# A change to a kernel

A Trainium2 kernel in raw Bass. Each change is traced through the code before it is run; then its result is given, and at the end why.

## The inputs

From the reference program:

~~~python
D_MODEL = 1024
BATCH = 1
SEQ = 1024
DEPTH = 1
DEC_BATCH = 1
DEC_SEQ = 32
PAST_LEN = 2048
CHUNK = 64
D_MIX = D_MODEL
D_MLSTM = D_MIX // 2
N_MLSTM_HEADS = 4
DH = D_MLSTM // N_MLSTM_HEADS
D_POOL = D_MIX - D_MLSTM
POOL_WINDOWS = (2, 4, 8, 16)
N_POOL_GROUPS = len(POOL_WINDOWS)
D_POOL_GROUP = D_POOL // N_POOL_GROUPS
POOL_STATE = max(POOL_WINDOWS) - 1
D_IN = 4 * D_MLSTM + 2 * N_MLSTM_HEADS + D_POOL
N_EXPERT_GROUPS = 4
EXPERTS_PER_GROUP = 4
N_EXPERTS = N_EXPERT_GROUPS * EXPERTS_PER_GROUP
TOP_K_INNER = 2
D_EXPERT = 512
EPS = 1e-6
M_INIT = -1e30
kernel_name = "hymba_mlstm_multipool_hiermoe_stream_step"
_drawn_inputs = setup_inputs
def setup_inputs(seed: int = 0) -> dict:
    key = jax.random.key(seed)
    ks = jax.random.split(key, 24)
    f32 = jnp.float32
    H = N_MLSTM_HEADS
    def nrm(k, shape, scale):
        return jax.random.normal(k, shape, f32) * scale
    b_gates = jnp.concatenate([nrm(ks[8], (DEPTH, H), 0.1),
                               jnp.linspace(3.0, 6.0, H, dtype=f32)[None, :] + nrm(ks[9], (DEPTH, H), 0.1)], axis=-1)
    return {
        'x_prompt': nrm(ks[0], (BATCH, SEQ, D_MODEL), 1.0),
        'x_sample': nrm(ks[1], (DEC_BATCH, DEC_SEQ, D_MODEL), 1.0),
        'state_mlstm_C': nrm(ks[2], (DEPTH, DEC_BATCH, H, DH, DH), 0.05),
        'state_mlstm_n': nrm(ks[3], (DEPTH, DEC_BATCH, H, DH), 0.05),
        'state_mlstm_m': nrm(ks[4], (DEPTH, DEC_BATCH, H), 1.0),
        'cache_pool': nrm(ks[5], (DEPTH, DEC_BATCH, POOL_STATE, D_POOL), 1.0),
        'norm1_g': 1.0 + nrm(ks[6], (DEPTH, D_MODEL), 0.02),
        'w_in': nrm(ks[7], (DEPTH, D_MODEL, D_IN), D_MODEL ** -0.5),
        'b_gates': b_gates,
        'mh_norm_g': 1.0 + nrm(ks[10], (DEPTH, D_MLSTM), 0.02),
        'pool_w': nrm(ks[11], (DEPTH, N_POOL_GROUPS, D_POOL_GROUP, D_POOL_GROUP), D_POOL_GROUP ** -0.5),
        'pool_scale': 1.0 + nrm(ks[12], (DEPTH, D_POOL), 0.1),
        'w_out': nrm(ks[13], (DEPTH, D_MIX, D_MODEL), D_MIX ** -0.5),
        'norm2_g': 1.0 + nrm(ks[14], (DEPTH, D_MODEL), 0.02),
        'w_router_group': nrm(ks[15], (DEPTH, D_MODEL, N_EXPERT_GROUPS), D_MODEL ** -0.5),
        'b_router_group': nrm(ks[16], (DEPTH, N_EXPERT_GROUPS), 0.01),
        'w_router_expert': nrm(ks[17], (DEPTH, D_MODEL, N_EXPERTS), D_MODEL ** -0.5),
        'b_router_expert': nrm(ks[18], (DEPTH, N_EXPERTS), 0.01),
        'w_gate': nrm(ks[19], (DEPTH, N_EXPERTS, D_MODEL, D_EXPERT), D_MODEL ** -0.5),
        'w_up': nrm(ks[20], (DEPTH, N_EXPERTS, D_MODEL, D_EXPERT), D_MODEL ** -0.5),
        'w_down': nrm(ks[21], (DEPTH, N_EXPERTS, D_EXPERT, D_MODEL), D_EXPERT ** -0.5),
        'norm_f_g': 1.0 + nrm(ks[22], (D_MODEL,), 0.02),
    }
def setup_inputs(seed=0):
    import zlib
    import numpy as np
    out = dict(_drawn_inputs(seed))
    spreads = {}
    factors = {'mh_norm_g': 3.517,
     'b_router_group': 5.02,
     'b_router_expert': 25.015,
     'norm_f_g': 8.017,
     'norm2_g': 3.296}
    for name, (base, spread) in spreads.items():
        noise = np.random.default_rng([zlib.crc32(name.encode()), seed]).standard_normal(out[name].shape)
        drawn = base * np.exp(spread * noise) if base else spread * noise
        out[name] = jnp.asarray(drawn.astype(out[name].dtype))
    for name, factor in factors.items():
        out[name] = (out[name] * factor).astype(out[name].dtype)
    return out
~~~

## The kernel

This version passes the check below. Parts that the changes do not touch are left out, as marked.

~~~python
import concourse.bass as bass
from concourse import mybir
from contextlib import ExitStack
def hymba_step(nc, x_prompt, x_sample, state_C, state_n, state_m, cache_pool, norm1_g, w_in, b_gates,
               mh_norm_g, pool_w, pool_scale, w_out, norm2_g, w_rg, b_rg, w_re, b_re,
               w_gate, w_up, w_down, norm_f_g,
               y_prompt, y_sample, C_prompt, n_prompt, m_prompt, pool_prompt,
               C_sample, n_sample, m_sample, pool_sample):
    F32, I32, U32 = mybir.dt.float32, mybir.dt.int32, mybir.dt.uint32
    ALU, ACT, AX = mybir.AluOpType, mybir.ActivationFunctionType, mybir.AxisListType
    P = 128
    D = x_prompt.shape[2]
# ... lines 13 to 18 left out
    NE, FE = w_gate.shape[1], w_gate.shape[3]
# ... lines 20 to 23 left out
    KD = D // P
    KF = FE // P
    NT = SEQ // P + 1
    LAST = NT - 1
# ... lines 28 to 35 left out
    NP, RP, NQ = 5, 30, 4
    BLOCK = NP * RP
    PIECE = D // NQ
    MAXB = -(-TOK // BLOCK)
    CAP = MAXB * BLOCK
    SLOTS = ((BLOCK, 1), (BLOCK, 1), (P, 5), (136, 2), (140, 2))
    NS = sum(n for _, n in SLOTS)
# ... lines 43 to 48 stand in the diff
    TABLE = -(-(NE * CAP + 32 * NP) // P) * P
    NR = EG + NE
    YB = (5, 6)
    YS = 7
    ZP = PIECE + 4
    FAR = 8192.0
    assert FAR > NQ * (TOK + 1)
    GB = (2, 3, 4, 0)
    KH, FH = KD // 2, KF // 2
    ids_d = nc.dram_tensor("ids_d", [TABLE, 2], F32).ap()
    h2_d = nc.dram_tensor("h2_d", [TOK + 1, D], F32).ap()
    ab_d = nc.dram_tensor("ab_d", [2, H, P], F32).ap()
    z_d = nc.dram_tensor("z_d", [TOK + 1, NQ * ZP], F32).ap()
    z_q = z_d.rearrange("t (q d) -> (t q) d", q=NQ)
    ctx = ExitStack()
    with ctx:
        def sb(name, shape, dt=F32):
            return ctx.enter_context(nc.sbuf_tensor(name, shape, dt))
# ... lines 67 to 72 left out
        wd = win[:, 2 * KD * FE:2 * KD * FE + KF * D].rearrange("p (k d) -> p k d", k=KF)
        wout = sb("wout", [P, KD, D])
        xbuf = sb("xbuf", [P, 4, D])
# ... lines 76 to 91 left out
        mixT = sb("mixT", [P, KD, P])
# ... lines 93 to 102 left out
        iof = sb("iof", [P, 64])
        ioi = lgT[:, 0:64].bitcast(I32)
        tokid = sb("tokid", [P, NT], I32)
        ent = sb("ent", [P, 2, NT, 2])
# ... lines 107 to 113 stand in the diff
        psc = sb("psc", [P, NG])
        bgt = sb("bgt", [P, 2 * H])
        brt = sb("brt", [P, NR])
        mhg = sb("mhg", [P, DM])
# ... lines 118 to 135 left out
        rt = sb("rt", [P, 160])
# ... lines 137 to 139 left out
        fs = sb("fs", [P, 5, NT + 2])
        units = sb("units", [P, 3, 2])
# ... lines 142 to 156 left out
        tab = sA[0:1, :, :].rearrange("p h t -> p (h t)")[:, 0:(NB + 1 - FX) * NE].rearrange("p (j e) -> p j e", e=NE)
# ... lines 158 to 161 left out
        tabf = kwf[0:1, 320:320 + 3 * (NB + 1)]
        picks = sig[:, 0, 0:NT * NE].rearrange("p (t e) -> p t e", t=NT)
        tabi = sb("tabi", [1, 2 * (NB + 1) + 3], I32)
        off = 2 * KD * FE + KF * D
        xg = wout[:, 0:2, :].rearrange("p a b -> p (a b)")[:, 0:NP * PIECE].rearrange("p (a d) -> p a d", a=NP)
        xgT = wout[:, 2:4, :].rearrange("p a b -> p (a b)")[:, 0:KD * NP * 32].rearrange(
            "p (k i a) -> p k i a", k=KD, a=NP)
        xgN = wout[:, 2:4, :].rearrange("p a b -> p (a b)")[:, 0:KD * NP * 32].rearrange("p (k n) -> p k n", k=KD)
        hid = win[:, off:off + KF * BLOCK].rearrange("p (k n) -> p k n", k=KF)
        off += KF * BLOCK
        sgl = win[:, off:off + 2 * BLOCK].rearrange("p (k n) -> p k n", k=2)
        off += 2 * BLOCK
        xgS = win[:, off:off + KD * NP * 32].rearrange("p (k a i) -> p k a i", k=KD, a=NP)
        assert off + KD * NP * 32 <= 15 * D
        PICKED = (LAST - 1, LAST)
        xp = [win[:, (15 + i) * D:(16 + i) * D].rearrange("p (k f) -> p k f", k=KD) for i in range(2)]
        xg1 = win[:, 17 * D:17 * D + NP * PIECE].rearrange("p (a d) -> p a d", a=NP)
        pick = [win[:, 19 * D + i * BLOCK:19 * D + (i + 1) * BLOCK].rearrange("p (a i) -> p a i", a=NP) for i in range(2)]
# ... lines 180 to 185 stand in the diff
        scrap = hT[:, :, :].rearrange("p k t -> p (k t)")
        scrap4 = h2T[:, :, :].rearrange("p k t -> p (k t)")
        few = mixT[:, :, :].rearrange("p k t -> p (k t)")
        tok = few[:, 0:4].rearrange("p (a n) -> p a n", n=2)
        ug, gi, u, gap, out_of_range, us, ub = (few[:, 4 + 2 * n:6 + 2 * n] for n in range(7))
        gi = gi.bitcast(I32)
        zi = few[:, 18:20].bitcast(I32)
# ... lines 193 to 200 stand in the diff
        x_in = [sem(f"x_in{i}") for i in range(4)]
        names = ["win_v", "win_o", "win_q", "win_k", "win_gu", "wout_in", "g1_in", "ident_ready", "small_in", "late_in", "ids_zeroed", "h2_filled",
                 "consts", "pool_step", "act_step", "dve_step",
                 "rs0", "xn_ready", "xT_done", "hT_ready", "v_done", "v_ready", "o_done", "eo_ready",
# ... lines 205 to 214 left out
        S = {n: sem(n) for n in names}
        gathered = sem("gathered")
        first = [sem(f"first{c}") for c in range(NP)]
        tok_in, gi_ready, base_in, idx_ready = sem("tok_in"), sem("gi_ready"), sem("base_in"), sem("idx_ready")
        took, y_read, z_main, z_over = sem("took"), sem("y_read"), sem("z_main"), sem("z_over")
        squared, summed, fs0, out_ready = sem("squared"), sem("summed"), sem("fs0"), sem("out_ready")
        out_main, out_over, seen_zeroed, nf_in = sem("out_main"), sem("out_over"), sem("seen_zeroed"), sem("nf_in")
# ... lines 222 to 229 left out
        dn_done = sem("dn_done")
# ... lines 231 to 254 left out
        def after(eng, name, count):
            eng.wait_ge(S[name], count)
# ... lines 257 to 259 left out
        def _(sp):
            def load_x(t):
                src = x_prompt[0, START[t]:START[t] + P, :] if t != DECP else x_sample[0, :, :]
                sp.dma_start(xbuf[0:ROWS[t], t % 4, :], src).then_inc(x_in[t % 4], 16)
# ... lines 264 to 270 left out
            def small(dst, src):
                sp.dma_start(dst, src, allow_slow_non_contiguous=True).then_inc(S["small_in"], 16)
# ... lines 273 to 279 left out
            def late(dst, src):
                sp.dma_start(dst, src, allow_slow_non_contiguous=True).then_inc(S["late_in"], 16)
# ... lines 282 to 291 left out
            sp.dma_start(ids_d.rearrange("(p n) a -> p n a", p=P), empty[:, :, :]).then_inc(S["ids_zeroed"], 16)
            sp.dma_start(h2_d[TOK, :].rearrange("(p n) -> p n", p=P), wr[:, 0, NR:NR + D // P]).then_inc(S["ids_zeroed"], 16)
            sp.dma_start(z_d[TOK, 0:D].rearrange("(p n) -> p n", p=P), wr[:, 0, NR:NR + D // P]).then_inc(S["ids_zeroed"], 16)
            sp.dma_start(z_d[TOK, D:NQ * ZP].rearrange("(p n) -> p n", n=D // P), wr[0:2, 0, NR:NR + D // P]).then_inc(S["ids_zeroed"], 16)
            load_x(3)
            def load_gate_up(e, half):
                for n, (dst, src) in enumerate(((wg, w_gate), (wu, w_up))):
                    sp.dma_start(dst[:, half * KH:(half + 1) * KH, :],
                                 src[0, bass.ds(e, 1), :, :].rearrange(
                                     "a (p k) f -> p (a k) f", p=P)[:, half * KH:(half + 1) * KH, :]
                                 ).then_inc(w_loaded[2 * half + n], 16)
            def load_down(e, half):
                sp.dma_start(wd[:, half * FH:(half + 1) * FH, :],
                             w_down[0, bass.ds(e, 1), :, :].rearrange(
                                 "a (k p) d -> p (a k) d", p=P)[:, half * FH:(half + 1) * FH, :]
                             ).then_inc(w_loaded[4 + half], 16)
# ... lines 308 to 316 left out
            for t in range(NT):
# ... lines 318 to 327 left out
                sp.dma_start(z_d[START[t]:START[t] + R, :].rearrange("p (q d) -> p q d", q=NQ)[:, :, 0:PIECE],
                             xbuf[0:R, t % 4, :].rearrange("p (q d) -> p q d", q=NQ)).then_inc(S["x1_stored"], 16)
# ... lines 330 to 340 left out
            for half in range(2):
                sp.wait_ge(*((gu_half, 2) if half == 0 else (gu_done, 8)))
                load_gate_up(1, half)
            for half in range(2):
                sp.wait_ge(*((d0_used, 2) if half == 0 else (dn_done, 4)))
                load_down(1, half)
            sp.dma_start(nfg, norm_f_g.rearrange("(a d) -> a d", a=1).broadcast_to([P, D])).then_inc(nf_in, 16)
            sp.dma_start(nfq, norm_f_g.rearrange("(q d) -> q d", q=NQ).unsqueeze(1).broadcast_to([NQ, 32, PIECE])).then_inc(nf_in, 16)
            after(sp, "table_ready", 1)
            nblocks = sp.value_load(tabi[0:1, 2 * (NB + 1):2 * (NB + 1) + 1], min_val=NE, max_val=NB)
            sooner = sp.value_load(tabi[0:1, 2 * (NB + 1) + 1:2 * (NB + 1) + 2], min_val=NE - 3, max_val=NB - 3)
            with sp.Fori(3, nblocks + 1) as j:
                e = sp.value_load(tabi[0:1, bass.ds(j - 1, 1)], min_val=0, max_val=NE - 1)
                for half in range(2):
                    sp.wait_ge(*((gu_half, j) if half == 0 else (gu_done, 4 * j)))
                    load_gate_up(e, half)
                for half in range(2):
                    sp.wait_ge(*((d0_used, j) if half == 0 else (dn_done, 2 * j)))
# ... lines 359 to 361 left out
        def _(pool):
            step = [0]
            def link(ins):
                step[0] += 1
                ins.then_inc(S["pool_step"], 1)
                pool.wait_ge(S["pool_step"], step[0])
            g = nc.gpsimd
            link(g.memset(ident[:, :], 0.0))
            g.affine_select(out=ident[:, :], in_=ident[:, :], compare_op=ALU.not_equal, fill=1.0,
                                 base=0, pattern=[[-1, P]], channel_multiplier=1).then_inc(S["ident_ready"], 1)
# ... lines 372 to 375 left out
            link(g.affine_select(out=ustrict[:, :], in_=ones[:, :], compare_op=ALU.is_gt, fill=0.0,
                                 base=0, pattern=[[1, P]], channel_multiplier=-1))
            link(g.memset(wr[:, :, NR:32], 0.0))
            link(g.memset(stk[:, :], 0.0))
            for q in range(4):
                link(g.affine_select(out=stk[:, :], in_=stk[:, :], compare_op=ALU.not_equal, fill=1.0,
                                     base=-32 * q, pattern=[[-1, NR]], channel_multiplier=1))
# ... lines 383 to 405 left out
            g.memset(pad[:, :], 0.0).then_inc(S["consts"], 1)
            def pool_mean(t):
# ... lines 408 to 429 left out
                g.tensor_tensor(dlt[:, :, 0:R], dlt[:, :, 0:R], cur[:, :, HIST:HIST + R],
                                ALU.subtract).then_inc(S["dlt_ready"], 1)
                pool.wait_ge(S["dlt_ready"], t + 1)
            def causal(t):
                R = ROWS[t]
                after(pool, "p_ready", t + 1)
                g.affine_select(out=dexp[0:R, :, 0:R], in_=dexp[0:R, :, 0:R], compare_op=ALU.is_ge, fill=0.0,
                                base=0, pattern=[[0, H], [1, R]], channel_multiplier=-1).then_inc(S["pt_ready"], 1)
            def scatter(t):
                R = ROWS[t]
                after(pool, "slot_ready", t + 1)
                for n, name in enumerate(("scat0", "scat1")):
                    g.indirect_dma_start(out=ids_d, out_offset=bass.IndirectOffsetOnAxis(
                        ap=slots[0:R, n, t:t + 1].bitcast(U32), axis=0),
                        in_=ent[0:R, n, t, :], in_offset=None).then_inc(S[name], 16)
# ... lines 445 to 452 stand in the diff
            def load_ids(row):
                src = ids_d[bass.ds(row, 32 * NP), :].rearrange("(i a) n -> i (a n)", a=NP)
                pool.dma_start(idraw.rearrange("p a n -> p (a n)"), src.unsqueeze(0).broadcast_to([NQ, 32, 2 * NP])
# ... lines 456 to 461 left out
            for i in range(NT + 2):
# ... lines 463 to 475 left out
                if i == LAST:
# ... lines 477 to 479 left out
                    pool.wait_ge(idt_ready, 1)
                    gather_tokens(first, xg1)
                elif 2 <= i:
# ... lines 483 to 498 stand in the diff
                g.indirect_dma_start(out=Z[:, 0:NQ, :].rearrange("p q d -> p (q d)"), out_offset=None, in_=z_d,
# ... lines 500 to 532 stand in the diff
                        bounds_check=rows - 1, oob_is_err=False).then_inc(out_main, 16)
                    if n > P:
                        g.indirect_dma_start(out=dst.rearrange("t (q d) -> (t q) d", q=NQ), out_offset=bass.IndirectOffsetOnAxis(
                            ap=own[:, 2 * c + 1:2 * c + 2].bitcast(U32), axis=0), in_=yo, in_offset=None,
                            bounds_check=NQ * rows - 1, oob_is_err=False).then_inc(out_over, 16)
# ... lines 538 to 540 left out
            fetch_block(2)
            after(pool, "x1_stored", 16 * NT)
            pool.wait_ge(seen_zeroed, 16)
            fetch_base(1)
# ... lines 545 to 585 stand in the diff
            step = [0]
            def link(ins):
                step[0] += 1
                ins.then_inc(S["act_step"], 1)
                act.wait_ge(S["act_step"], step[0])
# ... lines 591 to 594 left out
            def norm_in(t):
# ... lines 596 to 599 left out
                link(a.activation(xn[0:R, :], xbuf[0:R, t % 4, :], ACT.Square, accum_out=sm[0:R, 0:1]))
                rsqrt_start(sm[0:R, 0:1], R, 1, 1, 1.0 / D, "rs0")
            def v_out(t):
                R, b = ROWS[t], t % 2
                after(act, "v_done", t + 1)
                if t == DECP:
                    for h in range(H):
                        last = a.activation(vaug[0:R, b, h, 0:DH], B[turn_a(t)][R * h:R * h + R, 0:DH], ACT.Copy)
                    last.then_inc(S["v_ready"], 1)
                    return
                a.activation(vaug[0:R, b, :, 0:DH], bank(turn_a(t), R, H, DH), ACT.Copy).then_inc(S["v_ready"], 1)
# ... lines 611 to 629 left out
            def route_exps(t):
# ... lines 631 to 633 left out
                a.activation(rt[0:R, 30:31], rt[0:R, 29:30], ACT.Exp).then_inc(S["rexp"], 1)
# ... lines 635 to 642 left out
            def u_pair():
                after(act, "u_done", 2)
                for t in (0, DECP):
                    R, b = ROWS[t], t % 2
                    a.activation(ubuf[:, b, 0:3, HIST:HIST + R], pair_of(2, t, 0), ACT.Copy)
                    a.activation(ubuf[:, b, 3:4, HIST:HIST + R], pair_of(2, t, 1), ACT.Copy).then_inc(S["u_ready"], 1)
            def q_k(t):
                R, b = ROWS[t], t % 2
                after(act, "q_done", t + 1)
                a.activation(qT[:, b, :, 0:R], bank(turn_a(t), P, H, R), ACT.Copy).then_inc(S["q_ready"], 1)
                after(act, "k_done", t + 1)
                a.activation(kT[:, b, :, 0:R], bank(turn_b(t), P, H, R), ACT.Copy, scale=DH ** -0.5).then_inc(S["k_ready"], 1)
            def gates_u(t):
# ... lines 656 to 667 left out
                a.activation(ubuf[:, b, :, HIST:HIST + R], bank(turn_a(t), P, NG, R), ACT.Copy).then_inc(S["u_ready"], 1)
# ... lines 669 to 682 left out
            def mix_a(t):
                R = ROWS[t]
                after(act, "hmt2_done", t + 1)
                a.activation(mixT[:, 0:H, 0:R], bank(4, P, H, R), ACT.Copy).then_inc(S["mixa_ready"], 1)
# ... lines 687 to 701 left out
            for i in range(NT + 2):
# ... lines 703 to 737 left out
                if i == 3:
                    act.dma_start(z_q[0:NQ * TOK, PIECE:ZP].rearrange("(p n) d -> p n d", p=P),
                                  wr[:, 0, NR:NR + ZP - PIECE].unsqueeze(1).broadcast_to([P, NQ * TOK // P, ZP - PIECE])).then_inc(seen_zeroed, 16)
            after(act, "ulT_done", 1)
            for n in range(2):
                last = a.activation(uout[:, n, :], B[4 + n][0:HIST, :], ACT.Copy)
            last.then_inc(S["ul_out"], 1)
            after(act, "nT_done", 1)
            a.activation(gt[:, :, :], B[6][0:H, 0:2 * P].rearrange("p (a b) -> p a b", a=2), ACT.Copy
# ... lines 747 to 758 left out
            act.sem_inc(silu_ready, 4)
            def silus(j, n):
                for f in range(KF):
                    act.wait_ge(gu_done, 4 * j + (f + 1))
                    act.wait_ge(hid_ready, 4 * j + max(f - 1, 0))
                    a.activation(sgl[:, f % 2, 0:n], B[GB[f]][:, 0:n], ACT.Silu).then_inc(silu_ready, 1)
# ... lines 765 to 785 stand in the diff
                a.activation(fs[:, 2, 0:w], fs[:, 1, 0:w], ACT.Exp, scale=-0.5).then_inc(fs0, 1)
                act.preload_act_table_set("silu_and_others")
# ... lines 788 to 794 stand in the diff
            after(act, "scat1", 16 * NT)
            load_tokens(0)
            after(act, "table_ready", 1)
            nblocks = act.value_load(tabi[0:1, 2 * (NB + 1):2 * (NB + 1) + 1], min_val=NE, max_val=NB)
            sooner = act.value_load(tabi[0:1, 2 * (NB + 1) + 1:2 * (NB + 1) + 2], min_val=NE - 3, max_val=NB - 3)
            j0 = 1
            for n, count in SLOTS:
                with act.Fori(j0, j0 + count) as j:
                    block_of(j, n)
                j0 += count
            with act.Fori(NS + 1, sooner + 2) as j:
                block_of(j, BLOCK)
            block_of(sooner + 2, LR)
            block_of(sooner + 3, LR, False)
        @block.vector
        def _(dve):
            step = [0]
            def link(ins):
                step[0] += 1
                ins.then_inc(S["dve_step"], 1)
                dve.wait_ge(S["dve_step"], step[0])
            v = nc.vector
            def wide(x, shape):
                return x.unsqueeze(2).broadcast_to(shape)
            def newton(rows, ss, y0, c, n, scale):
                t1, t2 = sm[0:rows, c:c + n], sm[0:rows, c + n:c + 2 * n]
# ... lines 821 to 826 left out
            def norm_x(t):
# ... lines 828 to 831 left out
                v.tensor_scalar(xn[0:R, :], xbuf[0:R, t % 4, :], r, None, ALU.mult).then_inc(S["xn_ready"], 1)
# ... lines 833 to 922 left out
            def gaps(t):
# ... lines 924 to 929 left out
                v.tensor_reduce(out=rt[0:R, 29:30], in_=diff, axis=AX.X, op=ALU.add).then_inc(S["rexp_in"], 1)
# ... lines 931 to 947 left out
            def first_scale():
                dve.wait_ge(xt_raw, NP)
                v.tensor_tensor(xgS.rearrange("p k a i -> p k (a i)"), xgS.rearrange("p k a i -> p k (a i)"),
                                wide(g2m[:, :], [P, KD, NP * 32]), ALU.mult).then_inc(base_scaled, 1)
# ... lines 952 to 971 left out
            def seats(t):
                R, place = ROWS[t], rt[0:ROWS[t], 80:96]
                if t == LAST - 1:
                    place = kept[0:R]
                for n in range(2):
                    link(v.tensor_tensor(rt[0:R, 96 + 16 * n:112 + 16 * n], oh[0:R, t, n, :], place, ALU.mult))
                    link(v.tensor_reduce(out=slotf[0:R, n, t:t + 1], in_=rt[0:R, 96 + 16 * n:112 + 16 * n], axis=AX.X, op=ALU.add))
                v.tensor_copy(slots[0:R, :, t:t + 1], slotf[0:R, :, t:t + 1]).then_inc(S["slot_ready"], 1)
# ... lines 980 to 998 left out
            def gate_logs(t):
# ... lines 1000 to 1014 left out
                v.scalar_tensor_tensor(out=glg[0:R, H:2 * H], in0=z, scalar=0.0, in1=nd, op0=ALU.min,
                                       op1=ALU.subtract).then_inc(S["gl_ready"], 1)
# ... lines 1017 to 1046 left out
            def scans(t):
# ... lines 1048 to 1060 left out
                v.tensor_tensor(HM[0:H, 0:R], gi, bcs[:, 0:R], ALU.subtract).then_inc(S["scan_ready"], 1)
# ... lines 1062 to 1070 left out
            def residual(t):
                R = ROWS[t]
                for n, name in enumerate(("out0_done", "out_done")):
# ... lines 1074 to 1082 left out
                    v.tensor_tensor(xbuf[0:R, t % 4, 512 * n:512 * n + 512], B[b][0:R, :],
                                    xbuf[0:R, t % 4, 512 * n:512 * n + 512], ALU.add).then_inc(S["x1_ready"], 1)
# ... lines 1085 to 1091 left out
            def scale_x1(t):
                R, r = ROWS[t], sm[0:ROWS[t], 11:12]
                after(dve, "h2_stored", 16 * t)
                v.tensor_scalar(xn2[0:R, :], xbuf[0:R, t % 4, :], r, None, ALU.mult).then_inc(S["xn2_ready"], 1)
# ... lines 1096 to 1116 left out
            link(v.tensor_tensor(below[:, :, :], iof[:, 0:EPG].unsqueeze(2).broadcast_to([P, EPG, EPG]),
                                 iof[:, 0:EPG].unsqueeze(1).broadcast_to([P, EPG, EPG]), ALU.is_lt))
# ... lines 1119 to 1123 left out
            for i in range(NT + 2):
                if i == NT:
# ... lines 1126 to 1137 left out
                    first_turn(range(4, NP))
                    first_scale()
                    shares(LAST - 1)
                    residual(LAST)
                    places(LAST - 1)
                    h2_evac(LAST)
# ... lines 1144 to 1153 stand in the diff
                    first_rows()
                    shares(LAST)
                    seats(LAST)
                    break
# ... lines 1158 to 1208 left out
            NJ = NB + 1
            dve.wait_ge(S["rank_read"], NT)
            key, pos, size, base, over, ext, xin, xpos, thr, row1, row2, val = (vec[:, c, :] for c in range(12))
# ... lines 1212 to 1229 left out
            row = [1, NJ - FX, NE]
            ends, more, behind = rt[0:1, 60:62], rt[0:1, 100:100 + NJ - FX], rt[0:1, 130:130 + NJ - FX]
            def all_j(x):
                return x[0:1].unsqueeze(1).broadcast_to(row)
            link(v.tensor_tensor(cube[0:1, 1], cube[0:1, 0], wide(iof[0:1, 0:NE], [1, NE, NE]), ALU.mult))
            link(v.tensor_reduce(out=ej[:, 0:NE], in_=cube[0:1, 1].rearrange("p e f -> p f e"), axis=AX.X, op=ALU.add))
            link(v.tensor_tensor(tab[:, :, :], all_j(xin), wide(jx, row), ALU.is_le))
            link(v.tensor_copy(ends, ej[:, FX:NE]))
            link(v.tensor_reduce(out=ex, in_=tab[:, :, :], axis=AX.X, op=ALU.add))
            link(v.tensor_scalar(more, ex, NE - 0.5, None, ALU.is_lt))
            link(v.tensor_scalar(ex, ex, float(NE - 1), None, ALU.min))
            link(v.scalar_tensor_tensor(out=val, in0=xpos, scalar=float(-BLOCK), in1=size, op0=ALU.mult, op1=ALU.add))
            link(v.tensor_tensor(tab[:, :, :], all_j(iof[:, 0:NE]), wide(ex, row), ALU.is_equal))
            link(v.tensor_tensor(tab[:, :, :], tab[:, :, :], all_j(val), ALU.mult))
            link(v.memset(bj[:, 0:FX], 0.0))
            link(v.tensor_reduce(out=bx, in_=tab[:, :, :], axis=AX.X, op=ALU.add))
            link(v.scalar_tensor_tensor(out=bx, in0=jx, scalar=float(BLOCK), in1=bx, op0=ALU.mult, op1=ALU.add))
            link(v.tensor_tensor(bx, bx, more, ALU.mult))
            link(v.tensor_scalar(behind, jx, xin[0:1, NE - 1:NE], 0.5, ALU.subtract, ALU.is_ge))
            link(v.tensor_tensor(rt[0:1, 62:63], ends[:, 1:2], ends[:, 0:1], ALU.subtract))
            link(v.tensor_scalar(behind, behind, rt[0:1, 62:63], ends[:, 0:1], ALU.mult, ALU.add))
            link(v.tensor_tensor(ex, ex, behind, ALU.subtract))
            link(v.tensor_tensor(ex, ex, more, ALU.mult))
            link(v.tensor_tensor(ex, ex, behind, ALU.add))
            link(v.scalar_tensor_tensor(out=rj, in0=ej, scalar=float(CAP), in1=bj, op0=ALU.mult, op1=ALU.add))
            link(v.tensor_scalar(rj, rj, float(NE * CAP), None, ALU.min))
            link(v.tensor_copy(tabi[:, 0:NJ], ej))
# ... lines 1257 to 1263 stand in the diff
                dve.wait_ge(gathered, 16 * NP * j)
                dve.wait_ge(gx_ready, KD + j - 1)
                v.transpose(xgS.rearrange("p k a i -> p a k i"), xg.rearrange("p a (i k) -> p a k i", k=KD)).then_inc(xt_raw, 1)
            def gather_scale(j):
                dve.wait_ge(xt_raw, j + NP)
                dve.wait_ge(gu_done, 4 * j + 4)
                for h in range(2):
                    ks = slice(h * KH, (h + 1) * KH)
                    last = v.tensor_tensor(xgT[:, ks].rearrange("p k i a -> p k a i"), xgS[:, ks],
                                           g2m[:, ks].unsqueeze(2).unsqueeze(3).broadcast_to([P, KH, NP, 32]), ALU.mult)
                last.then_inc(gx_ready, 1)
            def products(j, n):
                for f in range(KF):
                    dve.wait_ge(silu_ready, 4 * j + (f + 1))
                    v.tensor_tensor(hid[:, f, 0:n], B[GB[f]][:, n:2 * n], sgl[:, f % 2, 0:n], ALU.mult).then_inc(hid_ready, 1)
            STEPS = 10
            def chained(ins, j, n, by=1):
                ins.then_inc(row_step, by)
# ... lines 1282 to 1356 stand in the diff
            products(1, SLOTS[0][0])
# ... lines 1358 to 1379 stand in the diff
                return nc.tensor.matmul(out, lhsT, rhs, start=first, stop=last)
            def transposed(b, src, rows, name, n=4, sems=S):
                for k in range(n):
# ... lines 1383 to 1719 left out
            for signal, credit in ((gu_half, 1), (gu_done, 4), (dn_done, 2), (d0_used, 1)):
                pe.sem_inc(signal, credit)
            def gate_up(j, N):
                pe.wait_ge(gx_ready, KD + j - 1)
                for half in range(2):
                    for f in range(KF):
                        for n, w in enumerate((wg, wu)):
                            if f == 0:
                                pe.wait_ge(w_loaded[2 * half + n], 16 * j)
# ... lines 1729 to 1735 left out
            def expert(j, N):
                gate_up(j, N)
                pe.wait_ge(y_read, j)
                for half in range(2):
                    ks = range(half * FH, (half + 1) * FH)
                    pe.wait_ge(hid_ready, 4 * j + FH * (half + 1))
                    pe.wait_ge(w_loaded[4 + half], 16 * j)
# ... lines 1743 to 1755 left out
            j0 = 1
# ... lines 1757 to 1761 left out
            sooner = pe.value_load(tabi[0:1, 2 * (NB + 1) + 1:2 * (NB + 1) + 2], min_val=NE - 3, max_val=NB - 3)
# ... lines 1763 to 1791 left out
~~~

## The check

Each version is built for the chip and then run in the instruction-level simulator with its race detector on. The run must end, and the outputs must be finite and agree with the reference within bounds. A version can fail by a data race, a semaphore race, a deadlock, NaN or inf, wrong values, a read of memory that it has not written, or a refusal by the build. The simulator fills memory that was never written with NaN and refuses most reads of bytes that still belong to an earlier tile.

## Change 1, to the kernel above

~~~diff
--- before.py
+++ after.py
@@ -43,6 +43,8 @@
     LR, FX = P, NE - 2
     SIZES = [n for n, count in SLOTS for _ in range(count)] + [BLOCK] * (FX - NS) + [LR] * 2
     SHORT = SIZES[:FX].count(P)
+    def longer_than(j0):
+        return sum(1 for n in SIZES[:j0 - 1] if n > P)
     NB = 2 * NE + 1
     assert NB >= NE + max((2 * TOK - m * min(SIZES)) // BLOCK + m for m in range(NE + 1))
     assert CAP >= min(SIZES) + -(-(TOK - min(SIZES)) // BLOCK) * BLOCK
@@ -107,7 +109,7 @@
         ecap = sb("ecap", [P, NE])
         empty = sb("empty", [P, TABLE // P, 2])
         epst = sb("epst", [P, 1])
-        pad = sb("pad", [1, 18])
+        pad = sb("pad", [1, 20])
         g1 = sb("g1", [P, KD])
         g2 = sb("g2", [P, KD])
         g2m = sb("g2m", [P, KD])
@@ -180,6 +182,7 @@
         PICKB = ((2, 0, 3), (3, 3, 6), (0, 6, 8))
         room = wout[:, 4:6, :].rearrange("p a b -> p (a b)")
         Z = room[:, 0:(NQ + 1) * ZP].rearrange("p (q d) -> p q d", q=NQ + 1)
+        ZN = xbuf[:, :, :].rearrange("p a d -> p (a d)")[:, 0:(NQ + 1) * ZP].rearrange("p (q d) -> p q d", q=NQ + 1)
         nfq = room[:, (NQ + 1) * ZP:(NQ + 1) * ZP + PIECE]
         yo = room[:, (NQ + 1) * ZP + PIECE:(NQ + 1) * ZP + 2 * PIECE]
         nfg, yt = wout[:, 6, :], wout[:, 7, :]
@@ -193,8 +196,9 @@
         osi = few[:, 20:24].bitcast(I32)
         own = few[:, 24:28].bitcast(I32)
         ss4 = few[0:32, 28:32]
+        tokn = few[:, 32:36].rearrange("p (a n) -> p a n", n=2)
         seen = Z[:, 0:NQ + 1:NQ, PIECE]
-        body = Z[:, 0:NQ, 0:PIECE]
+        body = ZN[:, 0:NQ, 0:PIECE]
         B = [ctx.enter_context(nc.psum_tensor(f"bank{i}", [P, 512], F32)) for i in range(8)]
         def bank(i, rows, a, b):
             return B[i][0:rows, 0:a * b].rearrange("p (a b) -> p a b", a=a)
@@ -445,8 +449,8 @@
                 for name in ("scat0", "scat1"):
                     after(pool, name, 16 * (t + 1))
             h2_q = h2_d.rearrange("t (q d) -> (t q) d", q=NQ)
-            def gather_tokens(to, dst=xg):
-                for c in range(NP):
+            def gather_tokens(to, dst=xg, pieces=range(NP)):
+                for c in pieces:
                     g.indirect_dma_start(out=dst[:, c, :], out_offset=None, in_=h2_q,
                                          in_offset=bass.IndirectOffsetOnAxis(ap=idt[:, c:c + 1].bitcast(U32), axis=0)
                                          ).then_inc(to[c], 16)
@@ -483,16 +487,16 @@
                     scatter(i - 2)
             side = [0]
             def stand(c):
-                c += side[0]
+                c = side[0] + (c or 9)
                 g.tensor_tensor(pad[:, c:c + 1], pad[:, 0:1], pad[:, 0:1], ALU.mult)
-            def fetch_block(j):
+            def fetch_block(j, pieces=range(NP)):
                 pool.wait_ge(ids_in, 16 * j)
                 pool.wait_ge(xt_raw, NP + j - 2)
                 stand(4)
                 add_quarter()
                 pool.wait_ge(idt_ready, j)
                 stand(1)
-                gather_tokens([gathered] * NP)
+                gather_tokens([gathered] * NP, xg, pieces)
             def fetch_base(j):
                 pool.wait_ge(gi_ready, j)
                 stand(2)
@@ -500,33 +504,33 @@
                                      in_offset=bass.IndirectOffsetOnAxis(ap=gi[:, 0:1].bitcast(U32), axis=0)).then_inc(base_in, 16)
                 g.indirect_dma_start(out=Z[:, NQ, :], out_offset=None, in_=z_q,
                                      in_offset=bass.IndirectOffsetOnAxis(ap=gi[:, 1:2].bitcast(U32), axis=0)).then_inc(base_in, 16)
-            def indices_read(j, longer):
-                pool.wait_ge(out_over, 32 * longer)
-                stand(7)
-                pool.wait_ge(out_main, 32 * (j - 1))
-                stand(8)
-            def keep_sums(j, n, longer):
+            def keep_sums(j, n):
                 pool.wait_ge(y_read, j + 1)
+                stand(3)
                 pool.wait_ge(idx_ready, j)
                 stand(6)
-                if longer is not None:
-                    indices_read(j, longer)
-                g.tensor_copy(own, osi).then_inc(took, 1)
-                stand(3)
                 g.indirect_dma_start(out=z_d, out_offset=bass.IndirectOffsetOnAxis(ap=zi[:, 0:1].bitcast(U32), axis=0),
-                                     in_=Z[:, 0:NQ, :].rearrange("p q d -> p (q d)"), in_offset=None,
+                                     in_=ZN[:, 0:NQ, :].rearrange("p q d -> p (q d)"), in_offset=None,
                                      bounds_check=TOK - 1, oob_is_err=False).then_inc(z_main, 16)
                 if n > P:
                     g.indirect_dma_start(out=z_q, out_offset=bass.IndirectOffsetOnAxis(ap=zi[:, 1:2].bitcast(U32), axis=0),
-                                         in_=Z[:, NQ, :], in_offset=None,
+                                         in_=ZN[:, NQ, :], in_offset=None,
                                          bounds_check=NQ * TOK - 1, oob_is_err=False).then_inc(z_over, 16)
             def sums_kept(j, n, longer):
                 pool.wait_ge(z_main, 16 * j)
                 if n > P:
-                    pool.wait_ge(z_over, 16 if longer is None else 16 * (longer + 1))
-            def store_rows(j, n):
+                    pool.wait_ge(z_over, 16 * (longer + 1))
+            def store_rows(j, n, longer):
+                pool.wait_ge(out_ready, j)
+                if not (isinstance(j, int) and j == 1):
+                    stand(5)
+                    pool.wait_ge(out_over, 32 * longer)
+                    stand(7)
+                    pool.wait_ge(out_main, 32 * (j - 1))
+                stand(8)
+                g.tensor_copy(own, osi).then_inc(took, 1)
                 pool.wait_ge(took, j)
-                stand(5)
+                stand(0)
                 for c, (dst, rows) in enumerate(((y_prompt[0], SEQ), (y_sample[0], DEC))):
                     g.indirect_dma_start(out=dst, out_offset=bass.IndirectOffsetOnAxis(
                         ap=own[:, 2 * c:2 * c + 1].bitcast(U32), axis=0), in_=yt, in_offset=None,
@@ -545,41 +549,45 @@
             after(pool, "table_ready", 1)
             nblocks = pool.value_load(tabi[0:1, 2 * (NB + 1):2 * (NB + 1) + 1], min_val=NE, max_val=NB)
             sooner = pool.value_load(tabi[0:1, 2 * (NB + 1) + 1:2 * (NB + 1) + 2], min_val=NE - 3, max_val=NB - 3)
-            spare = pool.value_load(tabi[0:1, 2 * (NB + 1) + 2:2 * (NB + 1) + 3], min_val=NE - 3 - SHORT, max_val=NB - 3 - SHORT)
+            spare = pool.value_load(tabi[0:1, 2 * (NB + 1) + 2:2 * (NB + 1) + 3], min_val=NE - 4 - SHORT, max_val=NB - 4 - SHORT)
             def row_of(j):
                 return pool.value_load(tabi[0:1, bass.ds(j + NB, 1)], min_val=0, max_val=NE * CAP)
             load_ids(row_of(3))
             fetch_block(3)
-            def turn(j, n, longer, more=True):
+            def turn(j, n, n_last, longer, more=True):
                 if more:
                     load_ids(row_of(j + 3))
-                keep_sums(j, n, longer)
+                if n_last:
+                    store_rows(j - 1, n_last, longer - (n_last > P))
+                keep_sums(j, n)
                 if more:
-                    fetch_block(j + 3)
+                    fetch_block(j + 3, range(3))
                 sums_kept(j, n, longer)
-                pool.wait_ge(out_ready, j)
                 fetch_base(j + 1)
-                store_rows(j, n)
-            turn(1, SLOTS[0][0], None)
-            k0, short = 2, 0
+                if more:
+                    gather_tokens([gathered] * NP, xg, range(3, NP))
+            turn(1, SLOTS[0][0], 0, 0)
+            j0 = 2
             for n, count in SLOTS[1:]:
-                with pool.Fori(k0, k0 + count) as k:
-                    turn(k, n, k0 - 1 if n == P else k - 1 - short)
-                k0 += count
-                short += count if n == P else 0
-            with pool.Fori(NS + 1, sooner + 1) as k:
-                turn(k, BLOCK, k - 1 - SHORT)
-            side[0] = 9
-            turn(sooner + 1, BLOCK, spare, False)
+                turn(j0, n, SIZES[j0 - 2], longer_than(j0))
+                if count > 1:
+                    with pool.Fori(j0 + 1, j0 + count) as j:
+                        turn(j, n, n, longer_than(j0) if n == P else j - (j0 - longer_than(j0)))
+                j0 += count
+            with pool.Fori(NS + 1, sooner + 1) as j:
+                turn(j, BLOCK, BLOCK, j - 1 - SHORT)
+            side[0] = 10
+            turn(spare + SHORT + 2, BLOCK, BLOCK, spare + 1, False)
             side[0] = 0
-            turn(sooner + 2, LR, spare + 1, False)
-            side[0] = 9
+            turn(sooner + 2, LR, BLOCK, spare + 2, False)
+            side[0] = 10
+            store_rows(sooner + 2, LR, spare + 2)
+            side[0] = 0
             pool.wait_ge(idx_ready, nblocks)
             stand(6)
-            indices_read(sooner + 3, spare + 1)
-            g.tensor_copy(own, osi).then_inc(took, 1)
-            pool.wait_ge(out_ready, nblocks)
-            store_rows(nblocks, LR)
+            store_rows(sooner + 3, LR, spare + 2)
+            pool.wait_ge(out_over, 32 * (spare + 2))
+            stand(4)
             pool.wait_ge(out_main, 32 * (sooner + 3))
         @block.scalar
         def _(act):
@@ -765,21 +773,22 @@
             def row_of(j):
                 return act.value_load(tabi[0:1, bass.ds(j + NB, 1)], min_val=0, max_val=NE * CAP)
             def load_tokens(row):
-                act.dma_start(tok[:, 0, :], ids_d[bass.ds(row, P), :]).then_inc(tok_in, 16)
-                act.dma_start(tok[:, 1, :], ids_d[bass.ds(row + P, 32), :].unsqueeze(0).broadcast_to([NQ, 32, 2])).then_inc(tok_in, 16)
+                act.dma_start(tokn[:, 0, :], ids_d[bass.ds(row, P), :]).then_inc(tok_in, 16)
+                act.dma_start(tokn[:, 1, :], ids_d[bass.ds(row + P, 32), :].unsqueeze(0).broadcast_to([NQ, 32, 2])).then_inc(tok_in, 16)
             def finish(j, n):
                 act.preload_act_table_set("natural_log_exp_and_others")
                 act.wait_ge(y_read, j + 1)
                 last = a.activation(scrap[:, 0:D].rearrange("p (q d) -> p q d", q=NQ), body, ACT.Square, accum_out=fs[:, 0, 0:1])
                 if n > P:
                     for q in range(NQ):
-                        last = a.activation(scrap4[0:32, q * PIECE:(q + 1) * PIECE], Z[32 * q:32 * q + 32, NQ, 0:PIECE], ACT.Square,
+                        last = a.activation(scrap4[0:32, q * PIECE:(q + 1) * PIECE], ZN[32 * q:32 * q + 32, NQ, 0:PIECE], ACT.Square,
                                             accum_out=ss4[:, q:q + 1])
-                last.then_inc(squared, 1)
-                if n > P:
-                    act.wait_ge(summed, j)
+                    last.then_inc(squared, 1)
+                    act.wait_ge(squared, 2 * j - 1)
+                    a.activation(scrap[0:32, D:D + NQ], ss4, ACT.Copy, accum_out=fs[0:32, 0, 1:2]).then_inc(squared, 1)
                 else:
-                    act.wait_ge(squared, j)
+                    last.then_inc(squared, 2)
+                act.wait_ge(squared, 2 * j)
                 w = 2 if n > P else 1
                 a.activation(fs[:, 1, 0:w], fs[:, 0, 0:w], ACT.Ln, bias=epst[:, :], scale=1.0 / D).then_inc(logged, 1)
                 act.wait_ge(logged, j)
@@ -788,7 +797,7 @@
             def block_of(j, n, more=True):
                 silus(j, n)
                 if more:
-                    act.wait_ge(y_read, j + 1)
+                    act.wait_ge(gi_ready, j)
                     load_tokens(row_of(j + 1))
                 finish(j, n)
             after(act, "scat0", 16 * NT)
@@ -1144,10 +1153,10 @@
                     dve.wait_ge(pick_ready, 1)
                     rms_x1(LAST)
                     partial_logits(LAST)
+                    seats(LAST - 1)
                     logits(LAST)
                     routing(LAST)
                     picks_of(LAST)
-                    seats(LAST - 1)
                     places(LAST)
                     gaps(LAST)
                     scale_x1(LAST)
@@ -1257,7 +1266,7 @@
             link(v.tensor_copy(tabi[:, NJ:2 * NJ], rj))
             link(v.tensor_scalar(rt[0:1, 0:1], xin[0:1, NE - 1:NE], float(NE), None, ALU.add))
             link(v.tensor_scalar(rt[0:1, 1:2], rt[0:1, 0:1], -3.0, None, ALU.add))
-            link(v.tensor_scalar(rt[0:1, 2:3], rt[0:1, 0:1], -3.0 - SHORT, None, ALU.add))
+            link(v.tensor_scalar(rt[0:1, 2:3], rt[0:1, 0:1], -4.0 - SHORT, None, ALU.add))
             v.tensor_copy(tabi[:, 2 * NJ:2 * NJ + 3], rt[0:1, 0:3]).then_inc(S["table_ready"], 1)
             dve.wait_ge(S["table_ready"], 1)
             def gather_turn(j):
@@ -1282,75 +1291,75 @@
                 dve.wait_ge(row_step, STEPS * (j - 1) + n)
             def units_of(j):
                 dve.wait_ge(tok_in, 32 * j)
-                chained(v.tensor_tensor(ub, tok[:, :, 0], units[:, 0, :], ALU.mult), j, 1)
+                chained(v.tensor_tensor(ub, tokn[:, :, 0], units[:, 0, :], ALU.mult), j, 1)
+                dve.wait_ge(y_read, j)
+                v.tensor_copy(tok, tokn)
+                v.tensor_tensor(ug, ub, units[:, 1, :], ALU.add)
                 v.tensor_tensor(gi, ub, units[:, 1, :], ALU.add).then_inc(gi_ready, 1)
-                v.tensor_tensor(ug, ub, units[:, 1, :], ALU.add)
             def places_of(j, n):
                 v_past = past[:, RS.index(n - P) if n > P else 0, :]
                 dve.wait_ge(gi_ready, j)
-                chained(v.tensor_tensor(u, ug, v_past, ALU.add), j, 2)
+                opening = isinstance(j, int) and j == 1
+                chained(v.tensor_tensor(u, ug, v_past, ALU.add), j, 7, 6 if opening else 1)
                 v.tensor_scalar(ub, u, FAR, None, ALU.add)
-                chained(v.tensor_tensor(gap, u, units[:, 2, :], ALU.subtract), j, 3)
-                chained(v.tensor_scalar(out_of_range, gap, 0.0, FAR, ALU.is_lt, ALU.mult), j, 4)
-                chained(v.scalar_tensor_tensor(out=us, in0=gap, scalar=FAR, in1=out_of_range, op0=ALU.add, op1=ALU.add), j, 5)
+                chained(v.tensor_tensor(gap, u, units[:, 2, :], ALU.subtract), j, 8)
+                chained(v.tensor_scalar(out_of_range, gap, 0.0, FAR, ALU.is_lt, ALU.mult), j, 9)
+                chained(v.scalar_tensor_tensor(out=us, in0=gap, scalar=FAR, in1=out_of_range, op0=ALU.add, op1=ALU.add), j, STEPS)
                 dve.wait_ge(base_in, 32 * j)
-                if not (isinstance(j, int) and j == 1):
+                if not opening:
                     dve.wait_ge(took, j - 1)
                 v.scalar_tensor_tensor(out=zi, in0=seen, scalar=FAR, in1=u, op0=ALU.mult, op1=ALU.add)
                 v.scalar_tensor_tensor(out=osi[:, 0:2], in0=seen, scalar=-FAR, in1=ub, op0=ALU.mult, op1=ALU.add)
                 v.scalar_tensor_tensor(out=osi[:, 2:4], in0=seen, scalar=-FAR, in1=us, op0=ALU.mult, op1=ALU.add).then_inc(idx_ready, 1)
                 dve.wait_ge(idx_ready, j)
-                v.tensor_scalar(Z[:, :, PIECE], Z[:, :, PIECE], 1.0, None, ALU.add)
+                v.tensor_scalar(ZN[:, :, PIECE], Z[:, :, PIECE], 1.0, None, ALU.add)
             def sums(j, n):
                 if n > P:
                     dve.wait_ge(dn_done, 2 * j + 1)
-                    v.scalar_tensor_tensor(out=Z[:, NQ, 0:PIECE], in0=B[YS][:, 0:PIECE], scalar=tok[:, 1, 1:2],
+                    v.scalar_tensor_tensor(out=ZN[:, NQ, 0:PIECE], in0=B[YS][:, 0:PIECE], scalar=tok[:, 1, 1:2],
                                            in1=Z[:, NQ, 0:PIECE], op0=ALU.mult, op1=ALU.add)
                 for c, b in enumerate(YB):
                     dve.wait_ge(dn_done, 2 * j + c + 1)
                     half = Z[:, 2 * c:2 * c + 2, 0:PIECE]
-                    last = v.scalar_tensor_tensor(out=half, in0=B[b][:, :].rearrange("p (q d) -> p q d", q=2), scalar=tok[:, 0, 1:2],
+                    last = v.scalar_tensor_tensor(out=ZN[:, 2 * c:2 * c + 2, 0:PIECE], in0=B[b][:, :].rearrange("p (q d) -> p q d", q=2), scalar=tok[:, 0, 1:2],
                                                   in1=half, op0=ALU.mult, op1=ALU.add)
                 last.then_inc(y_read, 1)
-            def rows_out(j, n, longer):
+            def rows_out(j, n, longer, base, n0, by=1):
                 w = 2 if n > P else 1
-                if n > P:
-                    dve.wait_ge(squared, j)
-                    v.tensor_reduce(out=fs[0:32, 0, 1:2], in_=ss4, axis=AX.X, op=ALU.add).then_inc(summed, 1)
                 dve.wait_ge(fs0, j)
                 y0, t1, t2 = fs[:, 2, 0:w], fs[:, 3, 0:w], fs[:, 4, 0:w]
                 v.tensor_scalar(t1, fs[:, 0, 0:w], 1.0 / D, EPS, ALU.mult, ALU.add)
-                chained(v.tensor_tensor(t2, y0, y0, ALU.mult), j, 6)
-                chained(v.tensor_tensor(t2, t2, t1, ALU.mult), j, 7)
-                chained(v.tensor_scalar(t2, t2, -0.5, 1.5, ALU.mult, ALU.add), j, 8)
+                chained(v.tensor_tensor(t2, y0, y0, ALU.mult), base, n0, by)
+                chained(v.tensor_tensor(t2, t2, t1, ALU.mult), base, n0 + 1)
+                chained(v.tensor_scalar(t2, t2, -0.5, 1.5, ALU.mult, ALU.add), base, n0 + 2)
                 if n > P:
-                    chained(v.tensor_tensor(t1, t2, y0, ALU.mult), j, 9)
+                    chained(v.tensor_tensor(t1, t2, y0, ALU.mult), base, n0 + 3)
                     for q in range(1, NQ):
                         last = v.tensor_copy(fs[32 * q:32 * q + 32, 3, 1:2], fs[0:32, 3, 1:2])
-                    chained(last, j, STEPS)
+                    chained(last, base, n0 + 4)
                 else:
-                    chained(v.tensor_tensor(t1, t2, y0, ALU.mult), j, STEPS, 2)
+                    chained(v.tensor_tensor(t1, t2, y0, ALU.mult), base, n0 + 4, 2)
                 if not (isinstance(j, int) and j == 1):
                     dve.wait_ge(out_main, 32 * (j - 1))
                 last = v.scalar_tensor_tensor(out=yt.rearrange("p (q d) -> p q d", q=NQ), in0=body, scalar=fs[:, 3, 0:1],
                                               in1=nfg.rearrange("p (q d) -> p q d", q=NQ), op0=ALU.mult, op1=ALU.mult)
                 if n > P:
                     if not (isinstance(j, int) and j == 1):
-                        dve.wait_ge(out_over, 32 * (longer - 1))
-                    last = v.scalar_tensor_tensor(out=yo, in0=Z[:, NQ, 0:PIECE], scalar=fs[:, 3, 1:2], in1=nfq,
+                        dve.wait_ge(out_over, 32 * longer)
+                    last = v.scalar_tensor_tensor(out=yo, in0=ZN[:, NQ, 0:PIECE], scalar=fs[:, 3, 1:2], in1=nfq,
                                                   op0=ALU.mult, op1=ALU.mult)
                 last.then_inc(out_ready, 1)
-            def finish(j, n, longer, more=True):
+            def block_of(j, n, n_last, longer, more=True):
+                if more:
+                    gather_turn(j)
+                products(j, n)
+                if more:
+                    gather_scale(j)
+                rows_out(j - 1, n_last, longer - (n_last > P) if n_last > P else None, j, 2)
                 places_of(j, n)
                 sums(j, n)
-                rows_out(j, n, longer)
                 if more:
                     units_of(j + 1)
-            def block_of(j, n, longer):
-                gather_turn(j)
-                products(j, n)
-                gather_scale(j)
-                finish(j, n, longer)
             v.memset(fs[:, 0, 0:2], 1.0).then_inc(y_read, 1)
             dve.sem_inc(hid_ready, 4)
             units_of(1)
@@ -1358,22 +1367,24 @@
             gather_turn(1)
             gather_scale(1)
             dve.wait_ge(nf_in, 32)
-            finish(1, SLOTS[0][0], 1)
-            nblocks = dve.value_load(tabi[0:1, 2 * NJ:2 * NJ + 1], min_val=NE, max_val=NB)
+            v.memset(ZN[:, :, PIECE:ZP], 0.0)
+            places_of(1, SLOTS[0][0])
+            sums(1, SLOTS[0][0])
+            units_of(2)
             sooner = dve.value_load(tabi[0:1, 2 * (NB + 1) + 1:2 * (NB + 1) + 2], min_val=NE - 3, max_val=NB - 3)
-            j0, short = 1 + SLOTS[0][1], 0
+            spare = dve.value_load(tabi[0:1, 2 * (NB + 1) + 2:2 * (NB + 1) + 3], min_val=NE - 4 - SHORT, max_val=NB - 4 - SHORT)
+            j0 = 2
             for n, count in SLOTS[1:]:
-                with dve.Fori(j0, j0 + count) as j:
-                    block_of(j, n, j - short)
-                if n == P:
-                    dve.sem_inc(summed, count)
-                    short += count
+                block_of(j0, n, SIZES[j0 - 2], longer_than(j0))
+                if count > 1:
+                    with dve.Fori(j0 + 1, j0 + count) as j:
+                        block_of(j, n, n, longer_than(j0) if n == P else j - (j0 - longer_than(j0)))
                 j0 += count
             with dve.Fori(NS + 1, sooner + 2) as j:
-                block_of(j, BLOCK, j - SHORT)
-            block_of(sooner + 2, LR, None)
-            products(sooner + 3, LR)
-            finish(sooner + 3, LR, None, False)
+                block_of(j, BLOCK, BLOCK, j - 1 - SHORT)
+            block_of(sooner + 2, LR, BLOCK, spare + 2)
+            block_of(sooner + 3, LR, LR, spare + 2, False)
+            rows_out(sooner + 3, LR, None, sooner + 4, 1)
         @block.tensor
         def _(pe):
             def mm(out, lhsT, rhs, first=True, last=True):
~~~

### Trace

1. The hunks in order:
- `longer_than(j0)` counts sizes above 128 before block j0.
- `pad` grows from 18 to 20 columns.
- `ZN`, 5 × 260 columns, is laid over `xbuf`; `body` moves to it. `tokn` takes `few[:, 32:36]`.
- `gather_tokens` and `fetch_block` gain `pieces`; `stand` maps 0 to 9.
- Pool's `keep_sums`, `sums_kept`, `store_rows` and `turn` are reordered, so block j-1's rows are stored in turn j. `spare` drops by one.
- ACT loads `tokn` after `gi_ready`, and sums `ss4` itself with `squared` counted two per block.
- `seats(LAST - 1)` moves ahead of `logits(LAST)`.
- DVE's `places_of` and `rows_out` are renumbered on `row_step`; `rows_out(j - 1)` runs inside block j; a memset of ZN's spare columns is added.

2. Block counts. SIZES begins 150, 150, 128×5, 136×2, 140×2, then 150s from 12; the SLOTS counts 1+1+5+2+2 give NS = 11. `longer_than` gives 1 at j0=2, 2 at 3, 2 at 8 and 4 at 10. In loops, j=9 gives 9-(8-2) = 3 (blocks 1, 2, 8), and j=12 gives 12-1-5 = 6 (1, 2, 8 to 11). Both agree.

3. The tail. `sooner` = nblocks-3 and `spare` = nblocks-4-5 = sooner-6. Turn `spare + SHORT + 2` is sooner+1. Long blocks before it number sooner-5 = spare+1; before sooner+2 they number spare+2. The final `out_over` wait, `32 * (spare + 2)`, equals all long stores. With 16 blocks, sooner = 13 and spare = 7, the stated minimum 16-4-5. The counts close.

4. Is `row_step` continuous? For block 1, units gives 1, the opening step adds 6 to reach 7, then 8, 9, 10. `units_of(2)` gives 11. Block 2's rows give 12, 13, 14, then 15 and 16 (long) or one step of two to 16 (short); places give 17 to 20. After the last block there is no units step, and `rows_out(..., sooner + 4, 1)` starts at one past 10*(sooner+3), ending at five. No wait misses its count.

5. Can the delayed store form a cycle? Pool turn j waits `out_ready` j-1. DVE produces it in block j after `gather_turn(j)`, which needs `gathered` 80j, issued by turn j-2 including its late pieces 3 and 4. `products(j)` needs ACT's silus, reached once `finish(j-1)` passed on `y_read` j. `places_of(j)` needs `base_in` 32j, issued at the end of turn j-1, and `took` j-1, from the start of turn j. Turn j-1's `fetch_block(j+2)` needs `xt_raw` NP+j, which is the first act of DVE block j. Every edge points backward. In block 1, `units_of(1)` waits `y_read` 1, given by the fs memset immediately above it. The last turns call no `fetch_block`, and `units_of(nblocks)` comes from block sooner+2. No cycle.

6. Are late gathers safe with `idt` and `xg`? The next `add_quarter` waits `xt_raw` for the previous block, whose transpose waited for all five pieces of `gathered`. The old `idt` has therefore been read and `xg` drained.

7. Token buffers. `gi_ready` j is on the last instruction of `units_of(j)`, after the reads of `tokn`, so ACT's `act.wait_ge(gi_ready, j)` frees it for the next load. `tok` is overwritten in `units_of(j+1)` after `y_read` j+1, when `sums(j)` has finished. `gi` is overwritten after `base_in` 32j, so its gather has ended. Columns 32 to 36 of `few` are clear of `ss4` at 28 to 32.

8. Z and ZN in steady state. `fetch_base(j+1)` overwrites Z after `y_read` j+1 and the z writes; DVE had finished reading Z. ZN for j+1 is first written after `base_in` 32(j+1), hence after `z_main` and any `z_over` of block j. ACT's squares over ZN finish before `fs0` j, which `rows_out(j)` waited on earlier on DVE. `rows_out(j)` reads ZN before `sums(j+1)` on the same in-order engine, with `idx_ready` between. `zi` is rewritten only after the same `base_in`; `osi` only after `took`. These close.

9. `fs`. ACT writes row 0 of block j after `y_read` j+1, when DVE's reads for j-1 have finished. The `ss4` sum on ACT waits `squared` 2j-1, so its read follows all four accumulators; the Ln waits 2j. Partitions 32 up of column 1 keep 1.0 from the memset. The Copy writes `scrap[0:32, D:D + NQ]`, columns 1024 to 1028 of `hT`. Is `hT` wider than 1024? Its declaration is left out, so this stays open.

10. Output stores. `own` is rewritten only after the earlier `out_main` and `out_over`. `yt` waits `out_main` 32(j-1), and `yo` waits for all earlier long stores: rows_out(2) gets 1, so 32. `idx_ready` j was waited in `keep_sums(j)`, or explicitly for the last block.

11. `stand` columns. The highest is 10+9 = 19, inside 20. Repeats of a column are separated by `took` or `idt_ready` waits; the side switch covers the two turns without `fetch_block`. Final `stand(4)` follows several `took` waits.

12. `seats(LAST - 1)` uses `kept` and rt 96 to 128. The printed order puts `places(LAST - 1)` before it, and `seats(LAST)` still comes last, so `slot_ready` counts keep their order. What routing does with those rt columns is left out.

13. First use of `xbuf` as ZN. `sums(1)` and `places_of(1)` follow `base_in` 32, whose gather followed `x1_stored` 16*NT, so all `xbuf` stores have ended. The memset `ZN[:, :, PIECE:ZP]` comes earlier: does a store still read slot 0 or 1? It follows `nf_in` 32, DMAs issued on SP after those stores and after block 1's gate, up and down waits. Both kinds spread over all 16 engines (128 or 32 partitions). The DMA page of the Trainium skill says that on one engine's queue a later completed descriptor implies an earlier one finished reading, and this hazard is only of a read. Whether SP also waits `x1_stored` in its loop is left out. This is the thinnest ordering in the change.

14. Finite padding: the memset gives columns 257 to 259 zeros and column 256 is rewritten each block, so the z rows carry defined data.

15. Weighing: counts, cycles and steady-state overlaps close. The riskiest new access is the memset over `xbuf`, held by `dve.wait_ge(nf_in, 32)`; a race there is the leading alternative, followed by the width of `hT`. No certain failure was found, so the forecast is a pass with moderate confidence.

Verdict before the run: it passes the check (chance of passing: 60 in 100).

### Result

The version passed the check. It also gave the right result on a Trainium2 chip.

## Why change 1 passed

A near version failed with a data race:

~~~text
RaceCondition: Single-core race (core 0)
WRITE(mixT) without proper synchronization with prior op READ(mixT) which is DVE instruction #934, but this WRITE is only synchronized with DVE instructions through #932.
Prior Instruction I-4737 : DVE TensorScalarPtr wait:S[dn_done]>=3 out=[dt.float32@xbuf_set+1040:[[4096, 128], [1, 256]]] in=[dt.float32@bank7_set:[[512, 128], [1, 256]], dt.float32@mixT_set+3:[[1024, 128], [1, 1]], dt.float32@wout_set+5136:[[8192, 128], [1, 256]]] op0=AluOpType.mult reverse0=False op1=AluOpType.add reverse1=False apply_transpose=False is_tensor_scalar_addr=False is_scalar_tensor_tensor=True is_tensor_tensor_scan=False negate_second_output=False 
[cut]
~~~

From that version to this one:

~~~diff
--- before.py
+++ after.py
@@ -1292,6 +1292,7 @@
             def units_of(j):
                 dve.wait_ge(tok_in, 32 * j)
+                chained(v.tensor_tensor(ub, tokn[:, :, 0], units[:, 0, :], ALU.mult), j, 1)
+                dve.wait_ge(y_read, j)
                 v.tensor_copy(tok, tokn)
-                chained(v.tensor_tensor(ub, tokn[:, :, 0], units[:, 0, :], ALU.mult), j, 1)
                 v.tensor_tensor(ug, ub, units[:, 1, :], ALU.add)
                 v.tensor_tensor(gi, ub, units[:, 1, :], ALU.add).then_inc(gi_ready, 1)
~~~

The tightest spot is `v.tensor_copy(tok, tokn)` in `units_of(j)`. It overwrites the weights that `sums(j - 1)` has just read as scalars on the same engine. `dve.wait_ge(y_read, j)` protects it. The fs memset makes `y_read` 1 and the last multiply-add of `sums(j - 1)` raises it to j, so all reads of `tok` are over.

The near version copied straight after the `tok_in` wait. Its message names a read at `mixT_set+3`, which is `tok[:, 1, 1:2]`, with bank 7 (`YS`), output at `xbuf_set+1040` (4 × 260, `ZN[:, NQ]`) and `dn_done` 3 = 2·1+1. That is the overflow row of `sums(1)`. The writer is cut off, and is likely the copy in `units_of(2)`. Its last known DVE point, #932, is likely the instruction that raised `idx_ready`, waited on in `places_of(1)`.

The rule comes from the message: the checker does not count DVE program order as ordering a read before a later overwrite, so a wait or an explicit drain must cover it. The Trainium skill measures only read-after-write there. The near version on a chip: not run.

The trace in hindsight. Step 7 decided it: "`tok` is overwritten in `units_of(j+1)` after `y_read` j+1, when `sums(j)` has finished". That is the wait the near version lacked, though step 15 ranked the memset over `xbuf` as riskier.

Step 13, "Both kinds spread over all 16 engines (128 or 32 partitions)", is false for the `nfq` load: its source leads with `NQ` = 4, so by the Trainium skill's rule k is at most 4. The `nfg` load, with 128 rows, still reaches 16, and `nf_in` 32 needs both.

The recounted block numbers, `row_step` values and long-store counts hold. The run shows no fault from the memset or the write at columns 1024 to 1028. Steps 9, 12 and 13 rested partly on left-out lines.

To carry over. When a change adds a copy that refreshes a buffer still read as a scalar operand by earlier VectorE instructions, check that a semaphore wait covering the last of those reads, or an explicit drain, stands before the copy; program order on that engine did not satisfy the checker.
